# A change to a kernel

A Trainium2 kernel in raw Bass. Each change is traced through the code before it is run; then its result is given, and at the end why.

## The inputs

From the reference program:

~~~python
D_MODEL = 1024
BATCH = 1
SEQ = 256
DEPTH = 1
DEC_BATCH = 1
DEC_SEQ = 64
PAST_LEN = 512
CHUNK = 64
N_META = 16
N_HEADS = 8
N_KV = 2
Q_PER_KV = N_HEADS // N_KV
HEAD_DIM = 64
D_ATTN = N_HEADS * HEAD_DIM
D_KV = N_KV * HEAD_DIM
WINDOW = 128
WIN_CHUNKS = WINDOW // CHUNK
ROPE_DIM = HEAD_DIM // 4
ROPE_THETA = 500000.0
D_RNN = D_MODEL
N_RNN_BLOCKS = 8
RNN_BLOCK = D_RNN // N_RNN_BLOCKS
CONV_W = 4
LRU_C = 8.0
N_GROUPS = 4
EXPERTS_PER_GROUP = 4
N_EXPERTS = N_GROUPS * EXPERTS_PER_GROUP
TOP_K_INNER = 2
D_EXPERT = 512
ALPHA = (2 * DEPTH) ** 0.25
BETA = (8 * DEPTH) ** -0.25
LN_EPS = 1e-5
D_IN = D_ATTN + 2 * D_KV + 2 * D_RNN + 2 * D_MODEL
IN_SPLITS = (D_ATTN, D_ATTN + D_KV, D_ATTN + 2 * D_KV, D_ATTN + 2 * D_KV + D_RNN, D_ATTN + 2 * D_KV + 2 * D_RNN)
kernel_name = 'hybrid_swa_sink_rglru_hmoe_stream_step'
~~~

The reference program's inputs, by name, type and shape:

~~~text
x_prompt: float32 [1, 256, 1024]
x_sample: float32 [1, 64, 1024]
cache_meta_k: float32 [1, 1, 16, 2, 64]
cache_meta_v: float32 [1, 1, 16, 2, 64]
cache_win_k: float32 [1, 1, 128, 2, 64]
cache_win_v: float32 [1, 1, 128, 2, 64]
state_conv: float32 [1, 1, 3, 1024]
state_h: float32 [1, 1, 1024]
meta_tokens: float32 [16, 1024]
ln_in_g: float32 [1024]
ln_in_b: float32 [1024]
w_in: float32 [1, 1024, 4864]
b_gate: float32 [1, 2048]
attn_sinks: float32 [1, 8]
conv_w: float32 [1, 4, 1024]
conv_b: float32 [1, 1024]
w_rg_a: float32 [1, 8, 128, 128]
b_rg_a: float32 [1, 1024]
w_rg_x: float32 [1, 8, 128, 128]
b_rg_x: float32 [1, 1024]
lru_lambda: float32 [1, 1024]
w_branch_attn: float32 [1, 512, 1024]
w_branch_rnn: float32 [1, 1024, 1024]
w_out: float32 [1, 1024, 1024]
ln1_g: float32 [1, 1024]
ln1_b: float32 [1, 1024]
w_group: float32 [1, 1024, 4]
b_group: float32 [1, 4]
w_router: float32 [1, 1024, 4, 4]
b_router: float32 [1, 4, 4]
w_gate: float32 [1, 16, 1024, 512]
w_up: float32 [1, 16, 1024, 512]
w_down: float32 [1, 16, 512, 1024]
ln2_g: float32 [1, 1024]
ln2_b: float32 [1, 1024]
~~~

## The kernel

This version passes the check below. Parts that the changes do not touch are left out, as marked.

~~~python
from contextlib import ExitStack
import numpy as np
import concourse.bass as bass
from concourse import mybir
F32 = mybir.dt.float32
F32R = mybir.dt.float32r
I32 = mybir.dt.int32
ALU = mybir.AluOpType
ACT = mybir.ActivationFunctionType
AX_X = mybir.AxisListType.X
P = 128
D = 1024
KD = D // P
SEQ, DEC, META = 256, 64, 16
NTOK = SEQ + DEC
NALL = NTOK + META
CHUNK, WIN = 64, 128
NH, NKV, HD = 8, 2, 64
# ... lines 19 to 25 left out
ALPHA = 2.0 ** 0.25
EPS = 1e-5
NG, EPG = 4, 4
NE = NG * EPG
# ... lines 30 to 32 left out
OUT_ROWS = (128, 128, DEC)
# ... lines 34 to 37 left out
FIRST, REST = 64, 32
CAP = FIRST + REST
LEVELS = NTOK // CAP
NOV = 2 * NTOK // (CAP + 1)
NITEM = NE + NOV
# ... lines 43 to 53 left out
def const_layout():
    cols, at = {}, 0
# ... lines 56 to 58 left out
        cols[name] = (at, at + n)
# ... lines 60 to 62 left out
def constants():
# ... lines 64 to 84 left out
    valid = np.array([[float(p < OUT_ROWS[j]) for j in range(3)] for p in range(P)])
# ... lines 86 to 96 left out
class Ring:
    def __init__(self, banks, full, free, names):
        self.banks, self.full, self.free = banks, full, free
        self.index = {n: i for i, n in enumerate(names)}
    def bank(self, name):
# ... lines 102 to 106 left out
    def claim(self, eng, name):
        _, free, n = self.sems(name)
        if n >= 1:
            eng.wait_ge(free, n)
        return self.bank(name)
    def arrived(self, eng, name):
        full, _, n = self.sems(name)
        eng.wait_ge(full, n + 1)
        return self.bank(name)
    def emptied(self, eng, name):
        _, free, n = self.sems(name)
        eng.wait_ge(free, n + 1)
    def f_full(self, name):
        return self.sems(name)[0]
    def f_free(self, name):
        return self.sems(name)[1]
class Steps:
    def __init__(self, eng, sem):
        self.eng, self.sem, self.n = eng, sem, 0
# ... lines 126 to 129 left out
    def settle(self):
        self.eng.wait_ge(self.sem, self.n)
# ... lines 132 to 139 left out
def chunk_blocks(c):
# ... lines 141 to 143 left out
    out, at, end = [], 0, off + hi - lo
# ... lines 145 to 148 left out
def pe_fills():
# ... lines 150 to 159 left out
    for c in range(CHUNKS + 1):
# ... lines 161 to 165 left out
        if c >= 1:
            m.append(("PV", c - 1))
    for p in range(0, KD, 2):
        m += [(kind, mm) for kind in ("ga", "gr_gate", "pa", "pr") for mm in (p, p + 1) if (kind, mm) != ("ga", 0)]
    s.append("tail")
    for kind, j in OUT_ORDER:
# ... lines 172 to 178 stand in the diff
HALF_GR = next(c for c in range(CHUNKS) if sum(GR_AFTER[:c + 1]) >= KD // 2)
def build(nc, t, outs):
    (y_prompt, y_sample, meta_k, meta_v, win_k, win_v, conv_p, h_p, new_k, new_v, conv_s, h_s) = outs
    with ExitStack() as ctx:
        def sb(name, shape, dt=F32):
            return ctx.enter_context(nc.sbuf_tensor(name, shape, dt))
        def sem(name):
            return ctx.enter_context(nc.semaphore(name))
# ... lines 187 to 199 left out
        NWORK = 3 * D + KD * (NALL + META) + 2 * KD * NTOK + 4 * NTOK + 160
        work = sb("work", [P, NWORK])
        const = sb("const", [P, NCONST])
        small = sb("small", [P, 900])
        index_i = sb("index_i", [P, NITEM], I32)
        slot_i = sb("slot_i", [P, 2, 3], I32)
        ctrl_i = sb("ctrl_i", [P, NWORD], I32)
        class Area:
            def __init__(self, tensor, base, end):
                self.t, self.at, self.end = tensor, base, end
            def take(self, *dims):
                n = int(np.prod(dims))
                ap = self.t[:, self.at:self.at + n]
                self.at += n
                assert self.at <= self.end, (self.at, self.end)
                if len(dims) == 2:
                    ap = ap.rearrange("p (a b) -> p a b", b=dims[1])
                if len(dims) == 3:
                    ap = ap.rearrange("p (a b c) -> p a b c", b=dims[1], c=dims[2])
                return ap
        def cst(name):
            return const[:, CC[name][0]:CC[name][1]]
        ident, before, ones = cst("ident"), cst("before"), cst("ones")
# ... lines 223 to 255 left out
        area = Area(work, 0, NWORK)
        rows = area.take(3, D)
        area.take(2 * HALF_Z)
        zh = z_high[:, :].rearrange("p (k n) -> p k n", n=NALL + META)
        rnnT = area.take(KD, NTOK)
        attnT = area.take(4, NTOK)
# ... lines 262 to 273 stand in the diff
        mtmp = [[gb[:, i, NTOK * w:NTOK * w + NTOK] for w in range(2)] for i in range(2)]
        fin = Area(slots, 2 * EXP, 3 * EXP)
        yg = [[fin.take(D) for _ in range(2)] for _ in range(3)]
        sm = Area(small, 0, 900)
        vrow = sm.take(P)
        vcol = sm.take(NVEC)
# ... lines 280 to 283 left out
        mv = sm.take(3, 2)
        rstd = sm.take(3)
        hba, hbx = sm.take(KD), sm.take(KD)
        hbg = sm.take(2 * KD)
        sp4, nsp4 = sm.take(KD), sm.take(KD)
        sp_t = [sm.take(KD) for _ in range(6)]
# ... lines 290 to 303 stand in the diff
        top = [rt.take(3) for _ in range(2)]
        g_hot, e_sel = rt.take(3, 4), rt.take(3, 4)
        hot = [rt.take(3, 4) for _ in range(2)]
        cross = rt.take(3, 4, 4)
        e_hot = [rt.take(3, NE) for _ in range(2)]
        rank, level, past = (rt.take(3, NE) for _ in range(3))
# ... lines 310 to 316 left out
        banks = [ctx.enter_context(nc.psum_tensor(f"bank{i}", [P, 512], F32)) for i in range(8)]
        names_m, names_s = pe_fills()
        M = Ring(banks[0:4], [sem(f"m_full{i}") for i in range(4)], [sem(f"m_free{i}") for i in range(4)], names_m)
        S = Ring(banks[4:8], [sem(f"s_full{i}") for i in range(4)], [sem(f"s_free{i}") for i in range(4)], names_s)
        TB, HB, TH, YB, BB = banks[0:2], banks[2:5], banks[5], banks[6], banks[7]
        SUM = [[banks[0], banks[1]], [banks[3], banks[4]], [banks[5], banks[7]]]
        z1_dram = nc.dram_tensor("z1_rows", [NTOK, D], F32, kind="Internal")
# ... lines 324 to 334 left out
        dve_step, act_step = sem("dve_step"), sem("act_step")
# ... lines 336 to 356 left out
        chosen = sem("chosen")
        selected = sem("selected")
        route_done = sem("route_done")
        zeroed, zero_out = sem("zeroed"), sem("zero_out")
        ctrl_done = sem("ctrl_done")
        rows_scaled2 = sem("rows_scaled2")
# ... lines 363 to 369 stand in the diff
        ya_full, ya_made = sem("ya_full"), sem("ya_made")
        y_out = [sem(f"y_out{i}") for i in range(3)]
        hb_full, hb_tanh, hb_half, hb_made = [sem(f"hb_{n}") for n in ("full", "tanh", "half", "made")]
        htb_full, htb_made = sem("htb_full"), sem("htb_made")
# ... lines 374 to 387 left out
        LAST = NE - 1
# ... lines 389 to 422 left out
        def _(sp):
# ... lines 424 to 426 left out
            sp.dma_start(rows[:, 0, :], xp[0:P, :]).then_inc(x_in[0], 16)
            sp.dma_start(const[:], t["const"]).then_inc(const_in, 16)
            sp.dma_start(rows[:, 1, :], xp[P:2 * P, :]).then_inc(x_in[1], 16)
            sp.dma_start(rows[0:DEC, 2, :], xs).then_inc(x_in[2], 16)
            sp.dma_start(rows[DEC:DEC + META, 2, :], t["meta_tokens"]).then_inc(x_in[2], 16)
            def unit(u):
# ... lines 433 to 446 left out
                elif u < U_OUT:
                    mp, kind = divmod(u - U_MERGE, 4)
                    cols = slice(256 * mp, 256 * mp + 256)
# ... lines 450 to 456 left out
                    else:
                        sp.dma_start(wide, w_pr[:, cols].rearrange("(k p) n -> p k n", p=P)).then_inc(done, 16)
# ... lines 459 to 507 left out
            sp.wait_ge(ctrl_done, 1)
            count = sp.value_load(ctrl_i[0:1, W_COUNT:W_COUNT + 1], min_val=0, max_val=NOV)
            with sp.If(count > 0):
                with sp.Fori(0, count) as v:
                    sp.wait_ge(ya_full, v + LAST)
                    e = sp.value_load(ctrl_i[0:1, bass.ds(v, 1)], min_val=0, max_val=NE - 1)
                    expert(e, 1)
            for j, dst in enumerate((y_prompt[0, 0:P, :], y_prompt[0, P:SEQ, :], y_sample[0])):
                sp.wait_ge(rows_ready, 7 + j)
                sp.dma_start(dst, rows[0:OUT_ROWS[j], j, :]).then_inc(out_done, 16)
# ... lines 518 to 521 left out
        def _(pool):
# ... lines 523 to 535 left out
            flat = "r h d -> r (h d)"
            pool.dma_start(kW, t["cache_win_k"][0, 0].rearrange(flat)).then_inc(cache_in, 16)
            pool.dma_start(vW, t["cache_win_v"][0, 0].rearrange(flat)).then_inc(cache_in, 16)
            pool.dma_start(kS[DEC:DEC + META, :], t["cache_meta_k"][0, 0].rearrange(flat)).then_inc(cache_in, 16)
            pool.dma_start(vS[DEC:DEC + META, :], t["cache_meta_v"][0, 0].rearrange(flat)).then_inc(cache_in, 16)
            low_of(pool, SPLIT[0], nc.gpsimd)
            nc.gpsimd.memset(merged[:, 0:4, :].rearrange("p k n -> p (k n)")[:, 0:D], 0.0).then_inc(zeroed, 1)
            pool.wait_ge(zeroed, 1)
            zeros = merged[0:REST, 0:4, :].rearrange("p k n -> p (k n)")[:, 0:D]
            for i in range(NE):
                pool.dma_start(y_dram[CAP * i + FIRST:CAP * (i + 1), :], zeros).then_inc(zero_out, 16)
            zeros = merged[0:CAP, 0:4, :].rearrange("p k n -> p (k n)")[:, 0:D]
            for i in range(NE, NITEM):
                pool.dma_start(y_dram[CAP * i:CAP * (i + 1), :], zeros).then_inc(zero_out, 16)
# ... lines 550 to 552 left out
            for j in range(3):
                n = TILE_ROWS[j]
                nc.gpsimd.tensor_scalar(rows[0:n, j, :], rows[0:n, j, :], ALPHA, None, ALU.mult).then_inc(scaled, 1)
            M.emptied(pool, ("qkv", 2, 2))
            pool.dma_start(vM[0:META, :], qkv[DEC:DEC + META, 2, QKV - P:QKV]).then_inc(vm_in, 16)
# ... lines 558 to 561 left out
            for ko, vo, j, lo, n in ((meta_k, meta_v, 2, DEC, META), (win_k, win_v, 1, 0, P), (new_k, new_v, 2, 0, DEC)):
                pool.dma_start(ko[0, 0].rearrange(flat), qkv[lo:lo + n, j, NH * HD:NH * HD + P]).then_inc(kv_out, 16)
                pool.dma_start(vo[0, 0].rearrange(flat), qkv[lo:lo + n, j, QKV - P:QKV]).then_inc(kv_out, 16)
# ... lines 565 to 567 left out
                           allow_slow_non_contiguous=True).then_inc(router_in, 16)
            pool.dma_start(br[:, 0:NG], t["b_group"]).then_inc(router_in, 16)
            pool.dma_start(br[:, NG:20], t["b_router"].rearrange("a g e -> a (g e)")).then_inc(router_in, 16)
            S.emptied(pool, "tail")
            pool.dma_start(conv_p[0, 0].rearrange("j (c p) -> (j c) p", p=P), stage_rows[0:24, :]).then_inc(tail_out, 16)
# ... lines 573 to 603 stand in the diff
            pool.wait_ge(y_out[1], 32 * (count + NE // 3))
            pool.wait_ge(yb_out, 16 + 64 * (count + total))
            nc.gpsimd.tensor_tensor(idle, eps, eps, ALU.add).then_inc(y_written, 1)
            pool.wait_ge(y_written, 1)
            pool.wait_ge(zero_out, 16 * NITEM)
            for j in range(3):
                for k in range(2):
                    nc.gpsimd.indirect_dma_start(
                        out=yg[j][k][0:OUT_ROWS[j], :], out_offset=None, in_=y_dram[:, :],
                        in_offset=bass.IndirectOffsetOnAxis(ap=slot_i[0:OUT_ROWS[j], k, j:j + 1], axis=0))\
                        .then_inc(yg_in[j], 16)
        @block.tensor
        def _(pe):
            pe.wait_ge(const_in, 16)
            def transpose_rows(kind, j, n):
                for h in range(2):
                    b = S.claim(pe, (kind, j, h))
                    for k in range(4):
                        kk = 4 * h + k
                        mm = nc.tensor.transpose(b[:, k * P:k * P + n], rows[0:n, j, kk * P:kk * P + P], ident[0:n, 0:n])
                    mm.then_inc(S.f_full((kind, j, h)), 1)
# ... lines 625 to 630 left out
            for u in range(3):
                pe.wait_ge(low_made, split_order(u) + 1)
                for j in range(3):
                    n = TILE_ROWS[j]
                    at = META + P * j
# ... lines 636 to 640 left out
                    for k in range(KD):
# ... lines 642 to 644 left out
                        mm = nc.tensor.matmul(b[0:n, 0:256], zl[k // 4][:, k % 4, z], wh[:, k, :], start=False, stop=(k == KD - 1))
                    mm.then_inc(M.f_full(("qkv", j, u)), 1)
            pe.wait_ge(vec_in, 128)
            b = S.claim(pe, "vec")
            nc.tensor.transpose(b[:, 0:NVEC], vrow[0:NVEC, :], ident[0:NVEC, 0:NVEC]).then_inc(S.f_full("vec"), 1)
            def chan_split(u, c, name, lo):
# ... lines 651 to 654 left out
                for k in range(KD):
                    nc.tensor.matmul(b[:, 0:NALL - lo], wh[:, k, o], zh[:, k, lo:NALL], start=(k == 0), stop=False)
                    nc.tensor.matmul(b[:, 0:NALL - lo], wh[:, k, o], zl[k // 4][:, k % 4, lo:NALL], start=False, stop=False)
                    mm = nc.tensor.matmul(b[:, 0:NALL - lo], wl[:, k, o], zh[:, k, lo:NALL], start=False, stop=(k == KD - 1))
                mm.then_inc(M.f_full(name), 1)
            def chan(u, c, name, rhs, kk):
# ... lines 661 to 665 left out
                for k in range(kk):
                    mm = nc.tensor.matmul(b[:, 0:n], w[:, k, o:o + P], rhs(k), start=(k == 0), stop=(k == kk - 1))
                mm.then_inc(M.f_full(name), 1)
# ... lines 669 to 671 left out
            for j in range(3):
                n = OUT_ROWS[j]
                b = M.claim(pe, ("QT", j))
                for c in range(4):
                    mm = nc.tensor.transpose(b[:, c * P:c * P + n], qkv[0:n, j, c * P:c * P + P], ident[0:n, 0:n])
                mm.then_inc(M.f_full(("QT", j)), 1)
            b = M.claim(pe, "KT")
            for j in range(3):
                n = TILE_ROWS[j]
                mm = nc.tensor.transpose(b[:, P * j:P * j + n], qkv[0:n, j, NH * HD:NH * HD + P], ident[0:n, 0:n])
            mm.then_inc(M.f_full("KT"), 1)
# ... lines 683 to 686 left out
            nc.tensor.transpose(b[:, P:P + DEC + META], kS[0:DEC + META, :], ident[0:DEC + META, 0:DEC + META])\
                .then_inc(M.f_full("KS"), 1)
# ... lines 689 to 696 left out
            def scores(c):
                for g in range(4):
# ... lines 699 to 702 left out
                    if c < 4:
                        lo, hi, _ = chunk_keys(c)
                        nc.tensor.matmul(b[:, 0:hi - lo], q, kT[hp, lo:hi], start=True, stop=True)
                        mm = nc.tensor.matmul(b[:, hi - lo:hi - lo + META], q, kT[hp, NTOK:NALL], start=True, stop=True)
                    else:
                        mm = nc.tensor.matmul(b[:, 0:WIN + DEC + META], q, kTs[hp, :], start=True, stop=True)
                    mm.then_inc(S.f_full(("S", c, g)), 1)
            def turn_probs(c):
                blocks = chunk_blocks(c)
                pe.wait_ge(prob_ready, c + 1)
                for i, (at, n) in enumerate(blocks):
                    b = M.claim(pe, ("PT", c, i))
                    for g in range(4):
                        mm = nc.tensor.transpose(b[0:n, g * P:g * P + P], prob[c % 2][:, g, at:at + n], ident)
                    mm.then_inc(M.f_full(("PT", c, i)), 1)
            def attend(c):
# ... lines 719 to 724 left out
                for kv in range(NKV):
                    for half in range(2):
                        g = 2 * kv + half
                        for i, (at, n) in enumerate(blocks):
# ... lines 729 to 734 left out
                            mm = nc.tensor.matmul(b[HD * kv:HD * kv + HD, half * P:half * P + P], v,
                                                  pT[0:n, i, g * P:g * P + P],
                                                  start=(i == 0), stop=(i == len(blocks) - 1))
                mm.then_inc(M.f_full(("PV", c)), 1)
# ... lines 739 to 771 left out
            nc.tensor.transpose(b[0:64, 0:P], stage, ident).then_inc(S.f_full("tail"), 1)
# ... lines 773 to 782 left out
            for kind, j in OUT_ORDER:
# ... lines 784 to 793 left out
                for h in range(2):
                    b = S.claim(pe, ("out", j, h))
                    for q in range(2):
# ... lines 797 to 799 left out
                        for k in range(KD):
                            mm = nc.tensor.matmul(b[0:n, 256 * q:256 * q + 256], merged[:, k, P * j:P * j + n], w[:, k, :],
                                                  start=(k == 0), stop=(k == KD - 1))
                    mm.then_inc(S.f_full(("out", j, h)), 1)
# ... lines 804 to 828 stand in the diff
                mm.then_inc(xt_full, 1)
            def tiles(bank, cols, lhsT, rhs, kk, m):
                for k in range(kk):
                    for j in range(P // m):
                        mm = nc.tensor.matmul(bank[m * j:m * j + m, cols], lhsT(k), rhs(k, j), start=(k == 0), stop=(k == kk - 1))
                return mm
            def hidden(item, s, n, full):
                pe.wait_ge(xt_made, item + 1)
# ... lines 837 to 840 left out
                tiles(HB[s], slice(256, 512), lambda k: xT[s][:, k, 0:FIRST],
                      lambda k, j: w_up[s][:, k, 256 * j:256 * j + 256], KD, FIRST).then_inc(full, 1)
            def down(i, s, n):
# ... lines 844 to 846 left out
                tiles(YB, slice(0, 512), lambda k: hT_a[:, P * (k % 2) + FIRST * (k // 2):P * (k % 2) + FIRST * (k // 2) + FIRST],
                      lambda k, j: w_down[s][:, k, 512 * j:512 * j + 512], KF, FIRST).then_inc(ya_full, 1)
            def turn_hidden(made, count, full):
                pe.wait_ge(made, count)
                for h in range(2):
                    mm = nc.tensor.transpose(TH[:, P * h:P * h + P], hid_a[:, P * h:P * h + P], ident)
                mm.then_inc(full, 1)
            def down_last():
                pe.wait_ge(lt_made, 1)
                for h in range(2):
                    pe.wait_ge(d_last[h], 16)
                    for k in (2 * h, 2 * h + 1):
                        for j in range(2):
                            x = hT_a[:, P * (k % 2) + FIRST * (k // 2):P * (k % 2) + FIRST * (k // 2) + FIRST]
                            mm = nc.tensor.matmul(YB[FIRST * j:FIRST * j + FIRST, :], x, w_down[0][:, k, 512 * j:512 * j + 512],
                                                  start=(k == 0), stop=(k == KF - 1))
                mm.then_inc(ly_full, 1)
            def turn_own():
                pe.wait_ge(own_made, 1)
                for j in range(3):
                    n = OUT_ROWS[j]
                    mm = nc.tensor.transpose(HB[2][:, P * j:P * j + n], own_rows[0][0:n, j].rearrange("p h c -> p (h c)"), ident[0:n, 0:n])
                mm.then_inc(own_full, 1)
            def add_last():
                pe.wait_ge(own_turned, 1)
                pe.wait_ge(ly_made, 1)
                for j in range(3):
                    n = OUT_ROWS[j]
                    for h in range(2):
                        half = slice(FIRST * h, FIRST * h + FIRST)
                        mm = nc.tensor.matmul(SUM[j][h][0:n, :], own_T[half, P * j:P * j + n], own_y[half, :], start=True, stop=True)
                    mm.then_inc(sum_full[j], 1)
            def rest(s, n, b, last=False):
# ... lines 880 to 886 left out
                    pe.wait_ge(done, count)
                pe.wait_ge(htb_made, b + 1)
                tiles(BB, slice(0, 256), lambda k: hT_b[:, REST * k:REST * k + REST],
                      lambda k, j: w_down[s][:, k, 256 * j:256 * j + 256], KF, REST).then_inc(yb_full, 1)
# ... lines 891 to 908 stand in the diff
            down(LAST - 1, 2, NE // 3 - 1)
# ... lines 910 to 916 stand in the diff
                    down(v + LAST, 1, v + NE // 3)
            turn_own()
# ... lines 919 to 924 stand in the diff
            add_last()
        @block.scalar
        def _(act):
            step = Steps(act, act_step)
            run = nc.scalar.activation
            def norm_rows_load(g, b):
                for i, name in enumerate((g, b)):
                    row = t[name] if len(t[name].shape) == 2 else t[name].rearrange("(o d) -> o d", o=1)
                    act.dma_start(gb[:, i, :], row.to_broadcast([P, D])).then_inc(norm_in, 16)
# ... lines 934 to 938 left out
            def token_high(j):
                n = TILE_ROWS[j]
                at = META + P * j
                for h in range(2):
# ... lines 943 to 945 left out
                    nc.scalar.copy(zh[:, 4 * h:4 * h + 4, at:at + n], b[:, :, 0:n]).then_inc(zh_made, 1)
# ... lines 947 to 971 left out
            for c in range(KD):
# ... lines 973 to 976 left out
                nc.scalar.copy(xpad[:, c, TP + 2 * GAP:XPAD], b[:, TP:NALL]).then_inc(M.f_free(("xr", c)), 1)
            high_of(act, SPLIT[7])
            for j in range(3):
                n = OUT_ROWS[j]
                b = M.arrived(act, ("QT", j)).rearrange("p (c x q) -> p x c q", c=4, q=CHUNK)
                for x in range(n // CHUNK):
                    cp = nc.scalar.copy(qT[:, 2 * j + x, :].rearrange("p (c q) -> p c q", q=CHUNK), b[:, x])
                cp.then_inc(M.f_free(("QT", j)), 1)
            b = M.arrived(act, "KT")
            nc.scalar.copy(kT, b[:, 0:NALL]).then_inc(M.f_free("KT"), 1)
            b = M.arrived(act, "KS")
            nc.scalar.copy(kTs, b[:, 0:WIN + DEC + META]).then_inc(M.f_free("KS"), 1)
# ... lines 989 to 1012 left out
            def gelu_input(cc):
                b = M.arrived(act, ("gr", cc))
                nc.scalar.copy(rnnT[:, cc, :], b[:, 0:NTOK]).then_inc(M.f_free(("gr", cc)), 1)
# ... lines 1016 to 1059 left out
            def turned(j):
                act.wait_ge(rows_ready, 3 + j + 1)
                n = OUT_ROWS[j]
                act.dma_start(z1_dram[P * j:P * j + n, :], rows[0:n, j, :]).then_inc(z1_out, 16)
                for h in range(2):
                    b = S.arrived(act, ("z1T", j, h)).rearrange("p (k n) -> p k n", n=P)
                    nc.scalar.copy(z1T[:, 4 * h:4 * h + 4, P * j:P * j + n], b[:, :, 0:n])\
                        .then_inc(S.f_free(("z1T", j, h)), 1)
# ... lines 1068 to 1079 left out
            def rows_out(i, s, n, item):
# ... lines 1081 to 1084 left out
                for h in range(2):
                    cols = slice(512 * h, 512 * h + 512)
                    dst = y_dram[item * CAP:item * CAP + FIRST, cols] if isinstance(item, int) else \
                        y_dram[bass.ds(item * CAP, FIRST), cols]
                    act.dma_start(dst, yo[s][FIRST * h:FIRST * h + FIRST, :]).then_inc(y_out[s], 16)
            def rest(i, b):
# ... lines 1091 to 1096 left out
                for j in range(4):
                    cols = slice(256 * j, 256 * j + 256)
                    dst = y_dram[i * CAP + FIRST:(i + 1) * CAP, cols] if isinstance(i, int) else \
                        y_dram[bass.ds(i * CAP + FIRST, REST), cols]
                    act.dma_start(dst, yo_b[REST * j:REST * j + REST, :]).then_inc(yb_out, 16)
            def maybe_rest(i):
# ... lines 1103 to 1109 stand in the diff
                    i = 3 * n + s
# ... lines 1111 to 1116 stand in the diff
                round_of(n, False)
            rows_out(LAST - 1, 2, NE // 3 - 1, LAST - 1)
            count, total = overflow_words(act)
            with act.If(count > 0):
                with act.Fori(0, count) as v:
                    gate_tanh(1, ha_full, v + NE, ha_tanh)
                    rest(v + NE, total + v)
                    rows_out(v + LAST, 1, v + NE // 3, v + NE)
            act.wait_ge(own_full, 1)
            nc.scalar.copy(own_T, HB[2][:, 0:NTOK]).then_inc(own_turned, 1)
            gate_tanh(0, la_full, 1, la_tanh)
# ... lines 1128 to 1133 stand in the diff
            for j in range(3):
                deviation(2, j, OUT_ROWS[j])
        @block.vector
        def _(dve):
            step = Steps(dve, dve_step)
            V = nc.vector
            tt, stt, ts = V.tensor_tensor, V.scalar_tensor_tensor, V.tensor_scalar
            def alone(inst):
                step(inst)
                step.settle()
# ... lines 1144 to 1157 left out
            def token_low(j):
                n = TILE_ROWS[j]
                at = META + P * j
# ... lines 1161 to 1184 left out
            tt(sp_t[0], sp_t[1], vc("lam", 0, KD), ALU.max).then_inc(lam_ready, 1)
# ... lines 1186 to 1193 left out
            for i, j in enumerate((2, 0, 1)):
# ... lines 1195 to 1206 left out
                tt(x2, rot[2][0:n], rot[3][0:n], ALU.add).then_inc(roped, 1)
# ... lines 1208 to 1285 left out
            def branch(h):
                four = slice(4 * h, 4 * h + 4)
                dve.wait_ge(gelu_tanh, h + 1)
                stt(rnnT[:, four, :], gel, 1.0, rnnT[:, four, :], ALU.add, ALU.mult).then_inc(gelu_done, 1)
# ... lines 1290 to 1319 left out
            dve.wait_ge(zero_out, 16 * NITEM)
            dve.wait_ge(yb_out, 16)
            for p in range(0, KD, 2):
# ... lines 1323 to 1330 left out
                for m in (p, p + 1):
                    for proj in ("pa", "pr"):
                        M.emptied(dve, (proj, m))
                    tt(merged[:, m, :], mtmp[m % 2][0], mtmp[m % 2][1], ALU.add).then_inc(merge_made, 1)
# ... lines 1335 to 1337 left out
            for j in range(3):
                n = OUT_ROWS[j]
                for h in range(2):
                    half = rows[0:n, j, 512 * h:512 * h + 512]
                    b = S.arrived(dve, ("out", j, h))
                    stt(half, b[0:n, :], 0.5, half, ALU.mult, ALU.add).then_inc(S.f_free(("out", j, h)), 1)
# ... lines 1344 to 1346 left out
            def bc(ap, *shape):
                return ap.to_broadcast([P, *shape])
# ... lines 1349 to 1371 left out
            alone(stt(e_sel, hot[0], -1e30, e_sel, ALU.mult, ALU.add))
            first_max(e_sel, top[1], hot[1])
            tt(exi[:, 12:15], top[1], top[0], ALU.subtract).then_inc(lg_exp_in, 1)
            for k in range(2):
                for j in range(3):
                    step(tt(e_hot[k][:, j].rearrange("p (g e) -> p g e", e=EPG), bc(g_hot[:, j, :].unsqueeze(2), 4, 4),
# ... lines 1378 to 1384 stand in the diff
            step.settle()
# ... lines 1386 to 1392 stand in the diff
            S.emptied(dve, "ranks")
            for m in range(1, LEVELS + 1):
                if m == 1:
                    step(ts(ov, count_e, float(CAP), None, ALU.is_gt))
                    step(ts(level, rank, float(CAP), None, ALU.is_ge))
                else:
                    step(stt(ov, count_e, float(CAP * m), ov, ALU.is_gt, ALU.add))
                    step(stt(level, rank, float(CAP * m), level, ALU.is_ge, ALU.add))
                step.settle()
            step(V.tensor_tensor_scan(ov_end, ones[:, 0:NE], ov, 0.0, ALU.mult, ALU.add))
# ... lines 1403 to 1408 stand in the diff
            alone(tt(level, level, past, ALU.mult))
            alone(tt(spot[:, 0], level, bc(cst("expert").unsqueeze(1), 3, NE), ALU.add))
            for w in range(2):
                for k in range(2):
                    step(tt(e_pick[:, w, k], e_hot[k], spot[:, w], ALU.mult))
            step.settle()
# ... lines 1415 to 1426 left out
            inst.then_inc(selected, 1)
# ... lines 1428 to 1432 left out
            step(V.tensor_copy(ctrl_i[:, W_COUNT:W_REST], ov_end[:, NE - 1:NE]))
            alone(ts(ov, count_e, float(FIRST), None, ALU.is_gt))
            alone(V.tensor_tensor_scan(ov_end, ones[:, 0:NE], ov, 0.0, ALU.mult, ALU.add))
            step(V.tensor_copy(ctrl_i[:, W_REST:W_BEFORE], ov))
# ... lines 1437 to 1450 stand in the diff
                dve.wait_ge(half, n)
                stt(out, th, 0.5, up, ALU.mult, ALU.mult).then_inc(made, 1)
            def silu_first(n, s):
                silu(n, th_a, hid_a, HB[s][:, 0:256], HB[s][:, 256:512], ha_tanh, ha_half, ha_made)
            def hidden_columns(n):
                dve.wait_ge(hta_full, n)
                V.tensor_copy(hT_a, TH[:, 0:256]).then_inc(hta_made, 1)
            def rest(b):
                silu(b + 1, th_b, hid_b, BB[:, 0:P], BB[:, P:2 * P], hb_tanh, hb_half, hb_made)
                dve.wait_ge(htb_full, b + 1)
                V.tensor_copy(hT_b, BB[:, 2 * P:3 * P]).then_inc(htb_made, 1)
# ... lines 1462 to 1482 stand in the diff
            dve.wait_ge(ha_made, LAST + count)
            dve.wait_ge(ya_full, LAST)
            places = [place[:, 3 * k:3 * k + 3] for k in range(4)]
            for k in range(2):
                step(stt(own[:, k, :], places[k], float(LAST), weight[k], ALU.is_equal, ALU.mult))
            step.settle()
# ... lines 1489 to 1493 left out
            tt(own_rows[0][:, :], own_rows[0][:, :], own_rows[1][:, :], ALU.add).then_inc(own_made, 1)
            def add_gathered(j):
                n = OUT_ROWS[j]
                dve.wait_ge(yg_in[j], 32)
                for k in range(2):
                    alone(stt(rows[0:n, j, :], yg[j][k][0:n, :], weight[k][0:n, j:j + 1], rows[0:n, j, :], ALU.mult, ALU.add))
# ... lines 1500 to 1505 stand in the diff
            dve.wait_ge(rows_scaled2, 3)
            for j in range(3):
                add_gathered(j)
            for j in range(4):
                if j < 3:
                    n = OUT_ROWS[j]
# ... lines 1512 to 1540 left out
~~~

## The check

Each version is built for the chip and then run in the instruction-level simulator with its race detector on. The run must end, and the outputs must be finite and agree with the reference within bounds. A version can fail by a data race, a semaphore race, a deadlock, NaN or inf, wrong values, a read of memory that it has not written, or a refusal by the build. The simulator fills memory that was never written with NaN and refuses most reads of bytes that still belong to an earlier tile. The race detector takes semaphore waits and drains, with what follows from them, as order. Queue order serves between TensorE's matmuls and transposes, except in the row-tile case below; on another engine it does not order a compute instruction's write after an earlier compute instruction's read, whatever the distance. It also counts as data races, when nothing orders them, two engines on one PSUM bank and 32-partition quadrant, reads included; two matmuls from different row tiles of one tiling mode into one bank and quadrant; and two Pool instructions in which different Q7 cores both read or both write the same 16 partitions, the cores being counted from each operand's start partition. A wait on an engine's compute instruction covers its earlier compute instructions. Most reads of SBUF or PSUM bytes last written under another tensor's name are refused, padding included.

## Change 1, to the kernel above

~~~diff
--- before.py
+++ after.py
@@ -172,7 +172,7 @@
         if (kind, j) == ("z1T", 2):
             s.append("logits")
         s += [(kind, j, h) for h in range(2)]
-    s += ["ranks", "index"]
+    s.append("ranks")
     return m, s
 OUT_ORDER = (("out", 0), ("out", 1), ("z1T", 0), ("out", 2), ("z1T", 1), ("z1T", 2))
 GR_AFTER = [3, 1, 1, 1, 1, 1]
@@ -262,12 +262,13 @@
         merged = area.take(KD, NTOK)
         z1T = rnnT
         ea = Area(work, 3 * D, NWORK)
-        xg = [ea.take(D) for _ in range(3)]
+        pick = [ea.take(3, CAP) for _ in range(3)]
+        xg = ea.take(D)
         xT = [ea.take(KD, CAP) for _ in range(3)]
         yo = [ea.take(512) for _ in range(3)]
         th_a, hid_a, hT_a = ea.take(256), ea.take(256), ea.take(256)
         th_b, hid_b, hT_b, yo_b = ea.take(P), ea.take(P), ea.take(P), ea.take(256)
-        own_rows = [xg[2][:, 384 * k:384 * k + 384].rearrange("p (j h c) -> p j h c", h=2, c=FIRST) for k in range(2)]
+        own_rows = [xg[:, 384 * k:384 * k + 384].rearrange("p (j h c) -> p j h c", h=2, c=FIRST) for k in range(2)]
         own_T = xT[2].rearrange("p k c -> p (k c)")[:, 0:NTOK]
         own_y = yo[2]
         gb = sb("norm_rows", [P, 2, D])
@@ -290,14 +291,15 @@
         mx, m_c, nm, es, rs, dn, rd = [sm.take(2, 4) for _ in range(7)]
         wr = sb("router", [P, KD, 20])
         br = sb("router_bias", [1, 20])
-        rt = Area(work, 3 * D + KD * (NALL + META) + KD * NTOK + 4 * NTOK, NWORK)
+        rt = Area(work, max(ea.at, 3 * D + KD * (NALL + META) + KD * NTOK + 4 * NTOK), NWORK)
         logit = rt.take(3, 20)
-        e_sum = rt.take(3, NE)
+        e_sum, e_upto = rt.take(3, NE), rt.take(3, NE)
         rank_hot = rt.take(2, 3 * CAP)
         item_hot = rt.take(2, 3 * NITEM)
         weight = [sm.take(3) for _ in range(2)]
         place = sm.take(12)
         own = sm.take(2, 3)
+        pick_rank = sm.take(3, NE)
         idle = sm.take(1)
         exi, exo = rt.take(15), rt.take(15)
         g_top, tie_top, slot_f = rt.take(3), rt.take(3), rt.take(6)
@@ -363,7 +365,10 @@
         g_in = [sem(f"gate_in{i}") for i in range(3)]
         u_in = [sem(f"up_in{i}") for i in range(3)]
         d_in = [sem(f"down_in{i}") for i in range(3)]
-        xg_in = [sem(f"xg_in{i}") for i in range(3)]
+        xg_in = sem("xg_in")
+        pick_made = sem("pick_made")
+        index_full = sem("index_full")
+        xr_full, xr_made = sem("rest_rows_full"), sem("rest_rows_made")
         xt_full, xt_made = sem("xt_full"), sem("xt_made")
         ha_full, ha_tanh, ha_half, ha_made = [sem(f"ha_{n}") for n in ("full", "tanh", "half", "made")]
         hta_full, hta_made = sem("hta_full"), sem("hta_made")
@@ -573,31 +578,18 @@
             pool.dma_start(conv_s[0, 0].rearrange("j (c p) -> (j c) p", p=P), stage_rows[24:48, :]).then_inc(tail_out, 16)
             pool.dma_start(h_p[0, 0].rearrange("(c p) -> c p", p=P), stage_rows[48:56, :]).then_inc(tail_out, 16)
             pool.dma_start(h_s[0, 0].rearrange("(c p) -> c p", p=P), stage_rows[56:64, :]).then_inc(tail_out, 16)
-            def scale_residual():
-                for j in range(3):
-                    for h in range(2):
-                        S.emptied(pool, ("z1T", j, h))
-                for j in range(3):
-                    n = OUT_ROWS[j]
-                    nc.gpsimd.tensor_scalar(rows[0:n, j, :], rows[0:n, j, :], ALPHA, None, ALU.mult).then_inc(rows_scaled2, 1)
-            def gather(i, s):
+            def gather(i):
                 nc.gpsimd.indirect_dma_start(
-                    out=xg[s][0:CAP, :], out_offset=None, in_=z1_dram[:, :],
-                    in_offset=bass.IndirectOffsetOnAxis(ap=index_i[0:CAP, i:i + 1], axis=0)).then_inc(xg_in[s], 16)
+                    out=xg[0:CAP, :], out_offset=None, in_=z1_dram[:, :],
+                    in_offset=bass.IndirectOffsetOnAxis(ap=index_i[0:CAP, i:i + 1], axis=0)).then_inc(xg_in, 16)
             pool.wait_ge(route_done, 1)
             pool.wait_ge(z1_out, 48)
-            for i in range(NE):
-                if i >= 3:
-                    pool.wait_ge(xt_full, i - 2)
-                gather(i, i % 3)
-                if i == 2:
-                    scale_residual()
             pool.wait_ge(ctrl_done, 1)
             count = pool.value_load(ctrl_i[0:1, W_COUNT:W_COUNT + 1], min_val=0, max_val=NOV)
             for v in range(NOV):
                 with pool.If(count > v):
                     pool.wait_ge(xt_full, NE + v)
-                    gather(NE + v, 1)
+                    gather(NE + v)
             total = word(pool, W_TOTAL, NE)
             pool.wait_ge(y_out[0], 32 * (NE // 3))
             pool.wait_ge(y_out[2], 32 * (NE // 3))
@@ -804,25 +796,38 @@
             logits(2).then_inc(S.f_full("logits"), 1)
             pe.wait_ge(chosen, 1)
             b = S.claim(pe, "ranks")
-            for j in range(3):
-                for i in range(j):
-                    nc.tensor.matmul(b[:, NE * j:NE * j + NE], ones, e_sum[:, i, :], start=(i == 0), stop=False)
-                nc.tensor.matmul(b[:, NE * j:NE * j + NE], before, e_sum[:, j, :], start=(j == 0), stop=True)
-            for i in range(3):
-                mm = nc.tensor.matmul(b[:, NE * 3:NE * 4], ones, e_sum[:, i, :], start=(i == 0), stop=(i == 2))
-            mm.then_inc(S.f_full("ranks"), 1)
-            pe.wait_ge(selected, 1)
-            b = S.claim(pe, "index")
-            for k in range(2):
-                for j in range(3):
-                    mm = nc.tensor.matmul(b[0:CAP, 0:NITEM], rank_hot[:, k, CAP * j:CAP * j + CAP], item_hot[:, k, NITEM * j:NITEM * j + NITEM],
-                                          start=(k == 0 and j == 0), stop=(k == 1 and j == 2))
-            mm.then_inc(S.f_full("index"), 1)
-            pe.wait_ge(route_done, 1)
-            def turn(i, s, n):
-                pe.wait_ge(xg_in[s], 16 * (n + 1))
+            flat = "p j e -> p (j e)"
+            nc.tensor.matmul(b[:, 0:NE], before, e_sum[:, 0, :], start=True, stop=True)
+            nc.tensor.matmul(b[:, NE:4 * NE], ones, e_upto.rearrange(flat), start=True, stop=False)
+            nc.tensor.matmul(b[:, NE:3 * NE], before, e_sum[:, 1:3, :].rearrange(flat), start=False, stop=True)\
+                .then_inc(S.f_full("ranks"), 1)
+            def overflow_index():
+                pe.wait_ge(selected, 1)
+                for k in range(2):
+                    for j in range(3):
+                        mm = nc.tensor.matmul(TB[1][0:CAP, 0:NITEM], rank_hot[:, k, CAP * j:CAP * j + CAP],
+                                              item_hot[:, k, NITEM * j:NITEM * j + NITEM],
+                                              start=(k == 0 and j == 0), stop=(k == 1 and j == 2))
+                mm.then_inc(index_full, 1)
+            def picked(bank, s, at, n):
+                for k in range(KD):
+                    for j in range(3):
+                        m = OUT_ROWS[j]
+                        z = rows[0:m, j, :].rearrange("t (p k) -> t k p", k=KD)
+                        mm = nc.tensor.matmul(bank[:, n * k:n * k + n], z[:, k, :], pick[s][0:m, j, at:at + n],
+                                              start=(j == 0), stop=(j == 2))
+                return mm
+            def choose(i, s):
+                pe.wait_ge(pick_made, i + 1)
                 wait_past(pe, xt_made, i)
-                cols = xg[s][0:CAP, :].rearrange("c (p k) -> c k p", k=KD)
+                picked(TB[0], s, 0, FIRST).then_inc(xt_full, 1)
+            def choose_rest(s, b):
+                picked(TB[1], s, FIRST, REST).then_inc(xr_full, 1)
+                pe.wait_ge(xr_made, b + 1)
+            def turn(v):
+                pe.wait_ge(xg_in, 16 * (v + 1))
+                pe.wait_ge(xt_made, v + NE)
+                cols = xg[0:CAP, :].rearrange("c (p k) -> c k p", k=KD)
                 for h in range(2):
                     for k in range(4):
                         mm = nc.tensor.transpose(TB[h][:, k * CAP:k * CAP + CAP], cols[:, 4 * h + k, :], ident[0:CAP, 0:CAP])
@@ -891,18 +896,24 @@
             def maybe_rest(i, s, n):
                 has, b = rest_words(pe, i)
                 with pe.If(has > 0):
+                    choose_rest(s, b)
                     rest(s, n, b)
-            pe.wait_ge(ctrl_done, 1)
             def round_of(n, first):
                 for s in range(3):
                     i = 3 * n + s
                     hidden(i, s, n, ha_full)
                     if not (first and s == 0):
                         down(i - 1, (s - 1) % 3, n if s else n - 1)
-                    turn(i + 1, (s + 1) % 3, n + (s + 1) // 3)
+                    choose(i + 1, (s + 1) % 3)
+                    if first and s == 0:
+                        pe.wait_ge(ctrl_done, 1)
+                    if first and s == 1:
+                        pe.wait_ge(route_done, 1)
                     maybe_rest(i, s, n)
                     turn_hidden(ha_made, i + 1, hta_full)
-            turn(0, 0, 0)
+                    if first and s == 0:
+                        overflow_index()
+            choose(0, 0)
             round_of(0, True)
             with pe.Fori(1, NE // 3) as n:
                 round_of(n, False)
@@ -910,7 +921,7 @@
             count, total = overflow_words(pe)
             with pe.If(count > 0):
                 with pe.Fori(0, count) as v:
-                    turn(v + NE, 1, v + NE // 3)
+                    turn(v)
                     hidden(v + NE, 1, v + NE // 3, ha_full)
                     rest(1, v + NE // 3, total + v)
                     turn_hidden(ha_made, v + NE, hta_full)
@@ -919,6 +930,7 @@
             hidden(LAST, 0, NE // 3, la_full)
             has, b = rest_words(pe, LAST)
             with pe.If(has > 0):
+                choose_rest(0, b)
                 rest(0, NE // 3, b + count, last=True)
             turn_hidden(la_made, 1, lt_full)
             down_last()
@@ -1103,7 +1115,6 @@
                 has, b = rest_words(act, i)
                 with act.If(has > 0):
                     rest(i, b)
-            act.wait_ge(route_done, 1)
             nc.scalar.copy(yo_b[:, 0:1], ident[:, 0:1]).then_inc(yb_made, 1)
             def round_of(n, first):
                 for s in range(3):
@@ -1111,6 +1122,8 @@
                     gate_tanh(s, ha_full, i + 1, ha_tanh)
                     if not (first and s == 0):
                         rows_out(i - 1, (s - 1) % 3, n if s else n - 1, i - 1)
+                    if first and s == 0:
+                        act.wait_ge(ctrl_done, 1)
                     maybe_rest(i)
             round_of(0, True)
             with act.Fori(1, NE // 3) as n:
@@ -1128,6 +1141,9 @@
             has, b = rest_words(act, LAST)
             with act.If(has > 0):
                 rest(LAST, b + count)
+            for j in range(3):
+                n = OUT_ROWS[j]
+                nc.scalar.mul(rows[0:n, j, :], rows[0:n, j, :], ALPHA).then_inc(rows_scaled2, 1)
             act.wait_ge(y_out[2], 32 * (NE // 3))
             act.wait_ge(ly_full, 1)
             nc.scalar.copy(own_y, YB[:, :]).then_inc(ly_made, 1)
@@ -1378,7 +1394,11 @@
                             bc(hot[k][:, j, :].unsqueeze(1), 4, 4), ALU.mult))
             step.settle()
             alone(tt(e_sum, e_hot[0], e_hot[1], ALU.add))
-            tt(e_sum, e_sum, bc(cst("valid").unsqueeze(2), 3, NE), ALU.mult).then_inc(chosen, 1)
+            step(tt(e_sum[:, 2, :], e_sum[:, 2, :], cst("valid")[:, 2:3].to_broadcast([P, NE]), ALU.mult))
+            step(tt(e_upto[:, 1, :], e_sum[:, 0, :], e_sum[:, 1, :], ALU.add))
+            step(V.tensor_copy(e_upto[:, 0, :], e_sum[:, 0, :]))
+            step.settle()
+            tt(e_upto[:, 2, :], e_upto[:, 1, :], e_sum[:, 2, :], ALU.add).then_inc(chosen, 1)
             dve.wait_ge(lg_exp, 1)
             step(V.tensor_reduce(g_top, exo[:, 0:12].rearrange("p (j g) -> p j g", g=NG), AX_X, ALU.add))
             step(ts(tie_top, exo[:, 12:15], 1.0, None, ALU.add))
@@ -1386,7 +1406,16 @@
             alone(tt(g_top, g_top, tie_top, ALU.mult))
             alone(V.reciprocal(weight[0], g_top))
             alone(tt(weight[1], weight[0], exo[:, 12:15], ALU.mult))
+            def pick_item(i):
+                slot = cst("iota_cap").unsqueeze(1).to_broadcast([P, 3, CAP])
+                mine = pick_rank[:, :, i].unsqueeze(2).to_broadcast([P, 3, CAP])
+                stt(pick[i % 3], slot, 1.0, mine, ALU.add, ALU.is_equal).then_inc(pick_made, 1)
+            def columns(i, s):
+                dve.wait_ge(xt_full, i + 1)
+                V.tensor_copy(xT[s][:, :, 0:FIRST], TB[0][:, :].rearrange("p (k c) -> p k c", c=FIRST)).then_inc(xt_made, 1)
             b = S.arrived(dve, "ranks")
+            alone(stt(pick_rank, b[:, 0:3 * NE].rearrange("p (j e) -> p j e", e=NE), 1.0, e_sum, ALU.add, ALU.mult))
+            pick_item(0)
             step(V.tensor_copy(rank, b[:, 0:3 * NE].rearrange("p (j e) -> p j e", e=NE)))
             V.tensor_copy(count_e, b[:, 3 * NE:4 * NE]).then_inc(S.f_free("ranks"), 1)
             step.settle()
@@ -1403,6 +1432,7 @@
             step(ts(past, level, 1.0, None, ALU.min))
             step(stt(spot[:, 1], level, -float(CAP), rank, ALU.mult, ALU.add))
             step.settle()
+            columns(0, 0)
             alone(stt(base, ov_end, float(NE - 1), ov, ALU.add, ALU.subtract))
             alone(tt(base, base, cst("expert"), ALU.subtract))
             alone(tt(level, level, bc(base.unsqueeze(1), 3, NE), ALU.add))
@@ -1437,14 +1467,17 @@
             step(V.tensor_copy(ctrl_i[:, W_TOTAL:NWORD], ov_end[:, NE - 1:NE]))
             tt(ctrl_i[:, W_BEFORE:W_TOTAL], ov_end, ov, ALU.subtract).then_inc(ctrl_done, 1)
             dve.wait_ge(ctrl_done, 1)
-            b = S.arrived(dve, "index")
-            V.tensor_copy(index_i[0:CAP, :], b[0:CAP, 0:NITEM]).then_inc(route_done, 1)
-            dve.wait_ge(route_done, 1)
-            def columns(i, s):
-                dve.wait_ge(xt_full, i + 1)
+            pick_item(1)
+            pick_item(2)
+            def overflow_columns(v):
+                dve.wait_ge(xt_full, v + NE + 1)
                 for h in range(2):
-                    cp = V.tensor_copy(xT[s][:, 4 * h:4 * h + 4, :], TB[h][:, 0:4 * CAP].rearrange("p (k c) -> p k c", c=CAP))
+                    cp = V.tensor_copy(xT[1][:, 4 * h:4 * h + 4, :], TB[h][:, 0:4 * CAP].rearrange("p (k c) -> p k c", c=CAP))
                 cp.then_inc(xt_made, 1)
+            def rest_columns(s, b):
+                dve.wait_ge(xr_full, b + 1)
+                V.tensor_copy(xT[s][:, :, FIRST:CAP], TB[1][:, 0:KD * REST].rearrange("p (k c) -> p k c", c=REST))\
+                    .then_inc(xr_made, 1)
             def silu(n, th, out, gate, up, tanh, half, made):
                 dve.wait_ge(tanh, n)
                 stt(th, th, 1.0, gate, ALU.add, ALU.mult).then_inc(half, 1)
@@ -1462,21 +1495,22 @@
             def maybe_rest(i):
                 has, b = rest_words(dve, i)
                 with dve.If(has > 0):
+                    rest_columns(i % 3, b)
                     rest(b)
-            columns(0, 0)
-            def round_of(n):
-                for s in range(3):
-                    i = 3 * n + s
-                    silu_first(i + 1, s)
-                    columns(i + 1, (s + 1) % 3)
-                    maybe_rest(i)
-                    hidden_columns(i + 1)
-            with dve.Fori(0, NE // 3) as n:
-                round_of(n)
+            for i in range(LAST):
+                silu_first(i + 1, i % 3)
+                columns(i + 1, (i + 1) % 3)
+                maybe_rest(i)
+                hidden_columns(i + 1)
+                if i == 0:
+                    dve.wait_ge(index_full, 1)
+                    V.tensor_copy(index_i[0:CAP, :], TB[1][0:CAP, 0:NITEM]).then_inc(route_done, 1)
+                if i + 3 < NE:
+                    pick_item(i + 3)
             count, total = overflow_words(dve)
             with dve.If(count > 0):
                 with dve.Fori(0, count) as v:
-                    columns(v + NE, 1)
+                    overflow_columns(v)
                     silu_first(v + NE, 1)
                     rest(total + v)
                     hidden_columns(v + NE)
@@ -1500,6 +1534,7 @@
             silu(1, th_a, hid_a, HB[0][:, 0:256], HB[0][:, 256:512], la_tanh, la_half, la_made)
             has, b = rest_words(dve, LAST)
             with dve.If(has > 0):
+                rest_columns(0, b)
                 rest(b + count)
             dve.wait_ge(lt_full, 1)
             V.tensor_copy(hT_a, TH[:, 0:256]).then_inc(lt_made, 1)
~~~

### Trace

1. The diff, hunk by hunk.
   - `pe_fills` drops the S fill "index".
   - `work`: `xg` becomes one 1024-word buffer, three `pick` tiles of [3, 96] appear, and `own_rows` aliases `xg`.
   - `rt` starts at a max, with `e_upto` added. `small` gains `pick_rank` (48 words).
   - Semaphores: one `xg_in`; new `pick_made`, `index_full`, `xr_full`, `xr_made`.
   - Pool loses the 16 regular gathers and `scale_residual`.
   - PE: three-matmul "ranks", index into TB[1], `choose`/`choose_rest` by matmul, `turn` for overflow only.
   - ACT: no `route_done` wait, a `ctrl_done` wait, and it now scales `rows`.
   - DVE: `e_upto`, `pick_item`, new copies, a static loop over 15 items.

2. Space and aliases. NWORK = 3072 + 2688 + 5120 + 1280 + 160 = 12320. From 3072: pick to 3936, xg to 4960, xT to 7264, yo to 8800, th_a/hid_a/hT_a to 9568, the `_b` tiles to 10208. `rt` then starts at max(10208, 9600) = 10208, leaving 2112 words. Its visible tiles take well under that: rank_hot 576, item_hot 132 (NITEM = 16 + 6), the rest mostly 48s. Some `rt` and `small` allocations are left out, so no exact sum is possible. Can ACT's early `yo_b` write spoil routing data? `yo_b` is 9952..10208, below `rt`. It aliases `merged`, whose PE readers finish before the logits work. Closed by the `max`.

3. Ranks. Columns 0:16 get before·e0 with start and stop. Columns 16:64 get ones·e_upto with start. That start clears the bank's bits but, by the Trainium skill's PSUM page, not its data, so 0:16 survive. The third matmul adds before·e1 and before·e2 to 16:48, where the bits are set. Column groups become e0 before; all e0 plus before e1; all e0+e1 plus before e2; total. This equals the old result. Columns 48:64 never get stop; on the chip that does no harm, since the same page says `last_mm` acts as 0x0. `e_upto[1]` and `[0]` are settled before `[2]` and `chosen`.

4. Is masking j=2 alone enough? OUT_ROWS is 128, 128, 64, so `valid` is 1 everywhere for j = 0 and 1. Yes.

5. Pick values. `pick_rank` = (rank+1)·e_sum gives 0 for a token not sent to the expert. `slot + 1` runs 1..96 if `iota_cap` starts at 0 (its definition is left out), so 0 never matches and rank ≥ 96 never matches. In `stt` only `b` is in PSUM, so the one-PSUM-input rule holds. `e_sum` is settled.

6. `picked`. `z` maps column p*8+k, the same order as the old `"c (p k) -> c k p"`. For TB[0], 8·64 = 512 columns fills one bank; for TB[1], 8·32 = 256. Each k group opens with start and ends before the next, so clearing bits harms nothing. K is 128, 128, 64, all starting at partition 0, so no two row tiles of one mode meet. `rows` j=2 is read only at 0:64.

7. First trip. DVE `pick_item(0)` makes pick_made 1; PE `choose(0,0)` makes xt_full 1; DVE `columns(0, 0)` makes xt_made 1; `hidden(0)` runs. DVE reaches `ctrl_done`, then picks 1 and 2 make pick_made 3. PE `choose(1,1)` needs 2 and xt_made 1. DVE `columns(1,1)` needs xt_full 2. PE then waits `ctrl_done`. No cycle. `overflow_index` comes after `turn_hidden(ha_made, 1)`; DVE waits `index_full` after `hidden_columns(1)`, then raises `route_done`. PE waits `route_done` in s == 1 before TB[1] can be written again. ACT's wait on `ctrl_done` depends on nothing ACT does later.

8. Middle trip, i = 7. `choose(8, 2)` needs pick_made 9; DVE made pick 8 at the end of i = 5. It needs xt_made 8, so TB[0] has been drained. `pick_item(10)` overwrites pick[1], used by item 7; DVE has already waited xt_full 8 and, through `hidden_columns(8)`, everything PE issued for item 7's rest. PE matmuls complete in order. No overwrite race. `choose_rest` waits `xr_made` b+1 before going on, so TB[1] is drained too.

9. Last and overflow. Items 0..15 make xt_full = xt_made = 16. Pool waits xt_full 16 for v=0, `turn(0)` waits xg_in 16 and xt_made 16, and `overflow_columns(0)` waits 17. For v=1 Pool waits 17, so `xg` has been read. xg_in never has two gathers outstanding in a way that satisfies a wait early, since the next gather follows the turn that waited. LAST uses xT[0] and pick[0], made at i = 12, both intact. `own_rows` in `xg` is written after `ha_made` LAST + count, hence after every turn.

10. `rows` scaling, by ACT now. PE readers: `choose(15)` precedes `hidden(LAST)`, whose `la_full` ACT waits on. A LAST rest reads rows later, but then ACT's own `rest(LAST, ...)` waits for PE's output beyond it. DVE's `silu` for LAST precedes its `rows_scaled2` wait, so no deadlock arises.

11. Are there other readers of `rows`? Yes: `act.dma_start(z1_dram[P * j:P * j + n, :], rows[0:n, j, :]).then_inc(z1_out, 16)`. Before the change, Pool ran `pool.wait_ge(z1_out, 48)` and only then `scale_residual`, which ordered the DMA read before the scaling write. Now `nc.scalar.mul(rows[0:n, j, :], ...)` on ACT has no `z1_out` wait beside it. Can a chain supply one?
    - Pool still waits 48, but its next signals are `xg_in` (only when count > 0) and `yg_in`, which DVE awaits after the scaling.
    - PE's `choose` reads SBUF `rows`, waits on DVE's `pick_made`, and no longer needs a gather. DVE's `route_done` comes from `index_full`, not the DMA.
    - `rows_ready` only precedes the DMA's issue.

12. Does ACT issuing the DMA order it? The Trainium skill's DMA page says the ordering an author has is the completion semaphore, and that completion is not FIFO per issuing engine. With overflow, `xg_in` reaches PE and then ACT and closes the path. With count = 0 no printed line does. ACT lines 1068 to 1079 and 1081 to 1084 are left out and could hold a `z1_out` wait; the old code did not need one there.

13. Other hazards, briefly. `gb` is separate. `yg` in `slots` is guarded by Pool's y_out waits. The static DVE loop creates 15 pairs of word loads instead of 3; the allocation helper is left out, so no refusal follows.

14. Weighing. Counts, slots, banks and arithmetic close. The remaining fault is the lost order between the z1 DMA read of `rows` and ACT's in-place multiply, a write after read that no printed wait covers when no expert overflows. An unseen ACT wait could rescue it. The forecast is a data race on `rows`.

Verdict before the run: it fails with a data race (chance of passing: 42 in 100).

### Result

The version passed the check. It also gave the right result on a Trainium2 chip.

## Why change 1 passed

A near version failed with a data race:

~~~text
RaceCondition: Single-core race (core 0)
READ(ctrl_i) without proper synchronization with prior op WRITE(ctrl_i) which is DVE instruction #364, but this READ is only synchronized with DVE instructions through #340.
Prior Instruction I-5519 : DVE TensorCopy wait:S[dve_step]>=229 out=[dt.int32@ctrl_i_set+7:[[40, 128], [1, 16]]] in=[dt.float32@work_set+11760:[[12448, 128], [1, 16]]]  update:S[dve_step]++1
Current Instruction I-4215 : ACT TensorLoad out=[R[Activation_tmp_load_ctrl_i_4214]] in=[dt.int32@ctrl_i_set+7:[[40, 1], [1, 1]]] 
~~~

From that version to this one:

~~~diff
--- before.py
+++ after.py
@@ -1123,4 +1123,6 @@
                     if not (first and s == 0):
                         rows_out(i - 1, (s - 1) % 3, n if s else n - 1, i - 1)
+                    if first and s == 0:
+                        act.wait_ge(ctrl_done, 1)
                     maybe_rest(i)
             round_of(0, True)
~~~

The easiest place to break is ACT's first read of the control words. Change 1 deletes `act.wait_ge(route_done, 1)`, which had put ACT after every `ctrl_i` write. At s == 0, the only wait that the printed call of `gate_tanh` names is `ha_full` 1 (its body is left out). PE can reach that after `columns(0, 0)`, which DVE issues before it writes `ctrl_i`. `act.wait_ge(ctrl_done, 1)` before the first `maybe_rest(i)` restores the order: the increment sits on DVE's last control write, and a wait on an engine's compute instruction covers its earlier compute instructions (the check's rule). Later trips inherit it.

Without that line, the message has an ACT TensorLoad at `ctrl_i_set+7` against a DVE TensorCopy of 16 words there, ordered only through #340 while the write is #364. With NOV = 6 that is likely `step(V.tensor_copy(ctrl_i[:, W_REST:W_BEFORE], ov))`.

The order between the `z1_dram` DMA's read of `rows` and ACT's `nc.scalar.mul` is not located in the printed lines when count is 0. The run reports no race there, and the chip's result was right, though one right run does not prove an order.

The trace in hindsight. Steps 11 and 12 carried the wrong forecast. They found no printed `z1_out` wait before `nc.scalar.mul(rows[0:n, j, :], ...)` and step 14 turned that into a race, although step 12 itself named unprinted ACT lines. The printed code supports an open question, not a finding; the passing version showed no such fault.

Step 7 tested "ACT's wait on `ctrl_done`" only for deadlock. It never asked what that wait replaces. The removed `act.wait_ge(route_done, 1)`, and `columns(0, 0)` standing before the `ctrl_i` writes, show that it is essential.

Step 2 miscounts. NALL + META = 352, so the term is 2816, not 2688. NWORK is 12448, as the near version's message also shows; the other bound of the max is 9728, and `rt` has 2240 words, not 2112. Its start at 10208 stands.

To carry over. When a change removes a late wait so that an engine can start earlier, list every read that wait covered, control-word loads included, and find the new wait before the first of them. A path that runs through unprinted lines stays an open question.
